# A change to a kernel

A Trainium2 kernel in raw Bass. Each change is traced through the code before it is run; then its result is given, and at the end why.

## The inputs

From the reference program:

~~~python
D_MODEL = 2048
BATCH = 1
SEQ = 256
DEPTH = 2
HEAD_DIM = 128
MIX_WIDTH = 2048
Q_BLOCK = 128
ROPE_THETA = 10000.0
EPS = 1e-6
MASKED = -1e30
FORCED = 1e9
NSA_HEADS = 8
NSA_KV_GROUPS = 2
NSA_CMP_LEN = 32
NSA_CMP_STRIDE = 16
NSA_CMP_HIDDEN = 256
NSA_SEL_LEN = 64
NSA_SEL_TOPN = 16
NSA_WINDOW = 512
DIFF_HEADS = 4
DIFF_QK_DIM = 64
DIFF_V_DIM = 128
DSA_HEADS = 12
DSA_KV_HEADS = 4
IDX_HEADS = 16
IDX_DIM = 64
DSA_TOPK_MAX = 256
MEM_HEADS = 4
MEM_LEN = 256
EVEN_SPLITS = (
    NSA_HEADS * HEAD_DIM,
    6 * NSA_KV_GROUPS * HEAD_DIM,
    NSA_HEADS * 3,
    NSA_HEADS * HEAD_DIM,
    DIFF_HEADS * 2 * DIFF_QK_DIM,
    DIFF_HEADS * 2 * DIFF_QK_DIM,
    DIFF_HEADS * DIFF_V_DIM,
    DIFF_HEADS * DIFF_V_DIM,
    MEM_HEADS * HEAD_DIM,
    MEM_HEADS * HEAD_DIM,
)
EVEN_IN = sum(EVEN_SPLITS)
ODD_IN = sum(ODD_SPLITS)
DEPTH_2 = 1
POOL_WIDTH = 1024
POOL_WINDOWS = (2, 4, 8, 16)
POOL_GROUPS = len(POOL_WINDOWS)
POOL_GROUP = POOL_WIDTH // POOL_GROUPS
def setup_inputs(seed=0):
    out = dict(first_inputs(seed))
    for name, value in second_inputs(seed + 1).items():
        if name != "x":
            out[name + "_2"] = value
    return out
def setup_inputs(seed=0):
    import zlib
    import numpy as np
    out = dict(_drawn_inputs(seed))
    spreads = {}
    factors = {'norm_gain': 3.049,
     'mem_norm_gain': 8.0,
     'mem_qk_gain': 8.0,
     'nsa_qk_gain': 8.0,
     'diff_qk_gain': 5.539,
     'diff_lambda': 7.103,
     'diff_subln_gain': 6.381,
     'dsa_qk_gain': 8.0,
     'g_mix_2': 4.806,
     'g_cross_2': 8.0,
     'g_mem_2': 8.0,
     'g_ffn_2': 64.0,
     'g_final_2': 7.839}
    for name, (base, spread) in spreads.items():
        noise = np.random.default_rng([zlib.crc32(name.encode()), seed]).standard_normal(out[name].shape)
        drawn = base * np.exp(spread * noise) if base else spread * noise
        out[name] = __import__('jax').numpy.asarray(drawn.astype(out[name].dtype))
    for name, factor in factors.items():
        out[name] = (out[name] * factor).astype(out[name].dtype)
    return out
~~~

## The kernel

This version passes the check below. Parts that the changes do not touch are left out, as marked.

~~~python
import math
from contextlib import ExitStack
import concourse.bass as bass
from concourse import mybir
import numpy as np
F32 = mybir.dt.float32
F32R = mybir.dt.float32r
BF16 = mybir.dt.bfloat16
I32 = mybir.dt.int32
U32 = mybir.dt.uint32
ALU = mybir.AluOpType
ACT = mybir.ActivationFunctionType
AX = mybir.AxisListType.X
P = 128
D = 2048
S = 256
NT = S // P
KC = D // P
DH = 128
EPS = 1e-6
MASKED = -1e30
# ... lines 22 to 31 stand in the diff
    f = np.float32
    out = {}
    out["ident"] = np.eye(P, dtype=f)
# ... lines 35 to 60 left out
    for g, w in enumerate((2, 4, 8, 16)):
        for i in range(S):
            n = min(i + 1, w)
# ... lines 64 to 69 stand in the diff
class Item:
    def __init__(self, src, shape):
        self.src, self.shape = src, shape
# ... lines 73 to 76 left out
def build_in(nc, A, out, ctx):
    def sb(name, shape, dt=F32):
        return ctx.enter_context(nc.sbuf_tensor(name, shape, dt))
    def sem(name):
        return ctx.enter_context(nc.semaphore(name))
    ps = ctx.enter_context(nc.psum_tensor("ps", [P, 8, 512], F32))
    sb("to_2048", [P, 480])
    x = sb("x", [P, NT, D])
    hT = sb("hT", [P, KC, 2, S], F32R)
    hT_hi, hT_lo = hT[:, :, 0], hT[:, :, 1]
# ... lines 87 to 94 stand in the diff
    identb = sb("identb", [P, P], BF16)
    causal = sb("causal", [P, NT, S], BF16)
    mask2 = sb("mask2", [P, NT, S], BF16)
    gains = sb("gains", [P, 7, KC])
    small = sb("small", [P, 256])
    def W(off, *shape):
        n = int(np.prod(shape))
        assert off + n <= WORK, (off, shape)
        v = work[:, off:off + n]
        if len(shape) == 2:
            v = v.rearrange("p (a b) -> p a b", a=shape[0])
        elif len(shape) == 3:
            v = v.rearrange("p (a b c) -> p a b c", a=shape[0], b=shape[1])
        return v
# ... lines 109 to 112 left out
    evac_act = sem("evac_act")
# ... lines 114 to 146 left out
    bank_done = sem("bank_done")
# ... lines 148 to 150 left out
    kept = sem("kept")
    gates_out = [sem(f"gates_out{b}") for b in range(2)]
# ... lines 153 to 158 stand in the diff
    fin_in = sem("fin_in")
    fin_sum = sem("fin_sum")
    fin_var = sem("fin_var")
    fin_sd = sem("fin_sd")
    dve_out = sem("dve_out")
# ... lines 164 to 166 left out
    gelu_done = sem("gelu_done")
    sums_done = sem("sums_done")
# ... lines 169 to 182 left out
    gate_ready = sem("gate_ready")
    gate_used = sem("gate_used")
    c_hi_done = sem("c_hi_done")
    c_lo_done = sem("c_lo_done")
    kv_out = sem("kv_out")
    out_done = sem("out_done")
    act_out = sem("act_out")
# ... lines 190 to 192 left out
        def __init__(self, w, c0, c1, dst, step=COLS, order=(0, 1, 2, 3)):
# ... lines 194 to 206 left out
    class OutGemm:
# ... lines 208 to 216 left out
        def part(self, p):
# ... lines 218 to 237 left out
    def part(name, k):
# ... lines 239 to 278 left out
    pq_act0, pq_dve0 = evacs[-1]
# ... lines 280 to 284 left out
    QTR = 32
    PARTS = E1 // QTR
    order = [("U", 0), ("U", 1)]
    for q in range(PARTS):
        order.append(("V", q))
        if q + 2 < PARTS:
            order.append(("U", q + 2))
# ... lines 292 to 297 stand in the diff
        def __init__(self, blocks, split=False, dve_only=False):
            self.first, self.blocks, self.split = len(turn_counts) - 1, blocks, split
            for b, (_, outs) in enumerate(blocks):
# ... lines 301 to 308 left out
    def head_turn(srcs, dst, scale=None):
# ... lines 310 to 315 left out
    def row_turn(src, gain, quarters=(0, 1, 2, 3), shift=0):
# ... lines 317 to 441 left out
    plan["y3"] = row_turn(Y, None, (0,))
    plan["x4"] = row_turn(Y, G_FFN)
# ... lines 444 to 469 stand in the diff
    V16 = W(12288, NT, 16, 16)
    I16F = W(12800, NT, 16, 16)
# ... lines 472 to 476 left out
    KEYS = W(16128, NT, 3, P)
    SKN = W(16896, 2, P)
    MXK = W(16896, NT, 8)
    I16U = W(17152, NT * 16, 16).bitcast(U32)
# ... lines 481 to 494 stand in the diff
    @block.sync
    def _(sp):
        for c, landing in ((0, mem_half), (D // 2, mem_in)):
            for t in range(NT):
                sp.dma_start(Y[:, t, c:c + D // 2], A["mem"][t * P:(t + 1) * P, c:c + D // 2]).then_inc(landing, 16)
# ... lines 500 to 521 left out
        for t in range(NT):
            sp.wait_ge(dve_out, t + 1)
# ... lines 524 to 585 left out
    def _(pe):
# ... lines 587 to 657 left out
        def out_part(g, p, rows=None, ahead=0, turning=None, side=None):
# ... lines 659 to 908 left out
        for _ in range(3):
# ... lines 910 to 927 left out
        for r, _ in enumerate(attend_steps(plan["as"])):
# ... lines 929 to 961 left out
        out_part(g_out2, 1, rows="y2", ahead=2, turning=("mem2", (3, 5, 6)))
# ... lines 963 to 975 left out
        for j in range(4):
            n = 4 * co_first + j
            pe.wait_ge(lo_done, n + 1)
            for t in range(NT):
# ... lines 980 to 982 left out
                for k in range(4):
                    hi, lo = hT_hi[:, k, t * P:(t + 1) * P], hT_lo[:, k, t * P:(t + 1) * P]
                    wh, wl = w_hi[:, n % RAW, k * 512:(k + 1) * 512], w_lo[:, n % RAW, k * 512:(k + 1) * 512]
# ... lines 986 to 1010 left out
        for g in range(4):
            if g >= 2:
                pe.wait_ge(evac_act, pq_act0 + g - 1)
                pe.wait_ge(evac_dve, pq_dve0 + g - 1)
            for j in range(4):
# ... lines 1016 to 1019 left out
                for k in range(4):
                    for c in range(4):
# ... lines 1022 to 1024 left out
                        last = j == 3 and k == 3
                        kc = 4 * j + k
                        pe.matmul(o, w_hi[:, n % RAW, a:a + P], hT_hi[:, kc], start=first, stop=False,
                                  skip_group_check=True)
                        pe.matmul(o, w_hi[:, n % RAW, a:a + P], hT_lo[:, kc], start=False, stop=False,
                                  skip_group_check=True)
                        mm = pe.matmul(o, w_lo[:, n % RAW, a:a + P], hT_hi[:, kc], start=False, stop=last,
                                       skip_group_check=True)
# ... lines 1033 to 1040 left out
        st.meet()
        def activations(i, s, q):
# ... lines 1043 to 1065 stand in the diff
            b = s % 2
            pe.wait_ge(rows_ready, 4 * i + n)
            pe.wait_ge(hot_ready, 4 * i + n)
            pe.wait_ge(kept, 4 * i + n)
            for k in range(TG):
                o = ps[:, 2 + 2 * b + k // 4, (k % 4) * E1:(k % 4 + 1) * E1]
                for n in range(3):
                    mm = pe.matmul(o, hot_r[:, b, k // 2, :, k % 2], hot_g[:, b, k // 2, n, :, k % 2],
                                   start=n == 0, stop=n == 2)
            mm.then_inc(gate_ready, 1)
        def outputs(i, s, q, first, last):
            pe.wait_ge(lo_done, 4 * i + (v_first[q] + s + 1))
# ... lines 1078 to 1096 stand in the diff
        with pe.Fori(0, LOOPS) as i:
            for s in range(RAW):
                activations(i, s, 0)
# ... lines 1100 to 1114 stand in the diff
            with pe.Fori(1, LOOPS - 1) as i:
                for s in range(RAW):
                    outputs(i, s, q, False, False)
            for s in range(RAW):
                outputs(LOOPS - 1, s, q, False, s == RAW - 1)
            if q < LASTU:
                pe.wait_ge(flushed, 2 * q + 2)
# ... lines 1122 to 1127 stand in the diff
    def sm(a, n=1):
        return small[:, a:a + n]
    def hv(ap, h):
        return ap.rearrange("p (h d) -> p h d", h=h)
    def head_jobs(t, c0, n, dh, g, scale=1.0, rope=True, step=None):
        step = step or n
# ... lines 1134 to 1150 left out
    def _(act):
# ... lines 1152 to 1155 left out
        def load(dst, src):
            act.dma_start(dst, src).then_inc(late_in, 16)
            late[0] += 16
        def loaded():
            act.wait_ge(late_in, late[0])
        def split(q, s, size):
            act.wait_ge(landed[s], 16 * q + 16)
            act.activation(w_hi[:, s, 0:size], raw[:, s, 0:size], ACT.Copy).then_inc(hi_done, 1)
# ... lines 1164 to 1168 left out
        def ahead(n, last=False):
# ... lines 1170 to 1203 left out
        def out_part(g, p, rows=None, fore=0, turning=None, side=None):
# ... lines 1205 to 1228 left out
        def turn_steps(T):
            for b, (srcs, outs) in enumerate(T.blocks):
                n = T.first + b
                if T.split:
                    act.wait_ge(turn_ready, n + 1)
                    for hi, lo, (c0, c1), gain in outs:
                        act.activation(hi, ps[:, 4 + n % 4, c0:c1], ACT.Copy,
                                       scale=1.0 if gain is None else gain).then_inc(turn_act, 1)
# ... lines 1237 to 1566 left out
        for r, _ in enumerate(attend_steps(plan["as"])):
# ... lines 1568 to 1600 left out
        for c in range(8):
            act.wait_ge(mix_ready, c // 2 + 1)
            act.activation(hT_hi[:, c], ps[:, 4 + c // 2, (c % 2) * S:(c % 2 + 1) * S], ACT.Copy,
                           scale=sm(176 + c)).then_inc(mix_hi, 1)
# ... lines 1605 to 1609 left out
        out_part(g_out2, 1, rows="y2", fore=2, turning=("mem2", (3, 5, 6)))
# ... lines 1611 to 1620 left out
        st.meet()
# ... lines 1622 to 1627 stand in the diff
            act.wait_ge(evac_dve, co_dve0 + j + 1)
            for t in range(NT):
                act.activation(Y[:, t, j * 512:(j + 1) * 512], x[:, t, j * 512:(j + 1) * 512], ACT.Square,
                               accum_out=sm(SQUARES + 4 * t + j)).then_inc(quarter_sq, 1)
# ... lines 1632 to 1640 left out
        act.activation(sm(NSD, 2), sm(NSUM, 2), ACT.Sqrt).then_inc(norm_sd, 1)
# ... lines 1642 to 1651 left out
        def pq_evac(g):
            act.wait_ge(item_used, 4 * (pq_first + g) + 4)
            act.activation(PQT[:, 4 * g:4 * g + 2], ps[:, 2 * (g % 2), :].rearrange("p (a t) -> p a t", a=2),
                           ACT.Copy).then_inc(evac_act, 1)
        def take_scores(g):
            act.wait_ge(key_ready, 2 * g + 1)
            act.activation(SC[:, 0, 4 * g:4 * g + 4], ps[:, 4 + 2 * g % 4, :].rearrange("p (a t) -> p a t", a=4),
                           ACT.Copy).then_inc(key_act, 1)
# ... lines 1660 to 1672 left out
        act.drain().then_inc(gelu_done, 2)
        st.meet()
        def activate(i, s, q):
            c = CTS[q % 2][:, bass.ds(4 * i + s, 1)].rearrange("p a t -> p (a t)")
            if q > 0:
                act.wait_ge(sums_done, 4 * i + ((q - 1) * QTR + s + 3))
# ... lines 1679 to 1685 stand in the diff
            act.wait_ge(gate_used, 4 * i + (s + 3))
            act.wait_ge(gates_out[s % 2], 32 * i + 16 * (s // 2 + 1))
            act.activation(STAGE[:, s % 2].rearrange("p (e t) -> p e t", t=TG),
                           ps[:, 2 + 2 * (s % 2):4 + 2 * (s % 2), :].rearrange("p a (t e) -> p e (a t)", t=TG // 2)[:, QTR:E1],
                           ACT.Copy).then_inc(kept, 1)
            act.wait_ge(kept, 4 * i + (s + 3))
            act.dma_start(gates_kept[:, :, bass.ds(4 * i + s, 1)].rearrange("p q a x -> p (q a) x"),
                          STAGE[:, s % 2].rearrange("p (q x) -> p q x", q=KEPT)).then_inc(gates_out[s % 2], 16)
        def fetch(q, k):
            if 0 <= k < PIECES:
                a, b = k * STEPS // PIECES, (k + 1) * STEPS // PIECES
                act.dma_start(GBUF[:, a:b].rearrange("p a e t -> p (a e t)"),
                              gates_kept[:, q - 1, a:b].rearrange("p a x -> p (a x)")).then_inc(gates_in, 16)
        def high(i, s, q):
            if not isinstance(i, int) or 4 * i + s >= 2 or q > LASTU:
# ... lines 1701 to 1727 stand in the diff
        settle()
# ... lines 1729 to 1731 left out
        act.drain().then_inc(kept, 2)
        for b in range(2):
            act.drain().then_inc(gates_out[b], 16)
        u_part(1)
        for q in range(PARTS):
            def v_step(i, s, last=False):
                if not (last and s == 3):
                    high(i + (s + 1) // 4, (s + 1) % 4, q)
                elif q == LASTU:
                    high(0, 0, q + 1)
                if not (last and s >= 2 and q == PARTS - 1):
# ... lines 1743 to 1748 stand in the diff
                        if i + s == 0 and q == 0:
                            for b in range(2):
                                act.wait_ge(gates_out[b], 16 + 16 * STEPS // 2)
                        if i + s == 0 and q == 1:
                            act.wait_ge(weighed, PIECES + QTR)
# ... lines 1754 to 1758 left out
                if q == 0:
                    act.wait_ge(weighed, PIECES)
# ... lines 1761 to 1764 left out
            else:
                for s in range(RAW):
                    v_step(0, s)
                with act.Fori(1, LOOPS - 1) as i:
                    for s in range(RAW):
                        v_step(i, s)
            for s in range(RAW):
# ... lines 1772 to 1800 stand in the diff
        done = st.done
# ... lines 1802 to 1804 left out
        def split(q, s, size):
            dve.wait_ge(hi_done, 4 * q + (s + 1))
            dve.tensor_tensor(w_lo[:, s, 0:size], raw[:, s, 0:size], w_hi[:, s, 0:size].bitcast(F32),
                              ALU.subtract).then_inc(lo_done, 1)
# ... lines 1809 to 1813 left out
        def ahead(n, last=False):
# ... lines 1815 to 1851 left out
        def out_part(g, p, rows=None, fore=0, turning=None, side=None):
# ... lines 1853 to 1970 left out
        def rotate_steps(src, dst, n, dh, C, Sn, r=None, rows=P, ta=TA, tb=TB_):
# ... lines 1972 to 2357 left out
        for r, _ in enumerate(attend_steps(plan["as"])):
# ... lines 2359 to 2394 left out
        out_part(g_out2, 1, rows="y2", fore=2, turning=("mem2", (3, 5, 6)))
# ... lines 2396 to 2495 left out
        for g in range(4):
            for j in range(4):
                ahead(4 * (pq_first + g) + j, g == 3 and j == 3)
                if g + j == 0:
                    turn_pair("x4")
                if g == 0 and j == 2:
# ... lines 2502 to 2507 stand in the diff
                    next(choosing)
                    next(choosing)
# ... lines 2510 to 2512 left out
        LOOPS = QTR // RAW
        def u_split(i, s, q):
            split(i + (u_first[q] // 4 + (s + 2) // 4), (s + 2) % 4, 2048)
# ... lines 2516 to 2521 left out
        for _ in choosing:
# ... lines 2523 to 2532 left out
        dve.drain().then_inc(sums_done, 1)
        turn(plan["keys"])
# ... lines 2535 to 2543 stand in the diff
            dve.tensor_tensor(hot_r[:, s % 2], IOTA_B.unsqueeze(1).broadcast_to([P, TP, P, 2]),
                              E1B[:, pairs].unsqueeze(2).broadcast_to([P, TP, P, 2]), ALU.is_equal
                              ).then_inc(rows_ready, 1)
            dve.wait_ge(hv_ready, 4 * i + (s + 1))
            dve.tensor_tensor(hot_g[:, s % 2], hot_e[:, s % 2].unsqueeze(2).broadcast_to([P, TP, 3, E1, 2]),
                              GATES[:, pairs].unsqueeze(3).broadcast_to([P, TP, 3, E1, 2]), ALU.mult
                              ).then_inc(hot_ready, 1)
        def weigh(i, s):
            dve.wait_ge(gate_ready, 4 * i + (s + 3))
            c = CTS[0][:, :, bass.ds(4 * TG * i + TG * s, TG)]
            dve.tensor_tensor(c, c, ps[:, 2 + 2 * (s % 2):4 + 2 * (s % 2), :].rearrange(
                "p a (t e) -> p e (a t)", t=TG // 2)[:, 0:QTR], ALU.mult).then_inc(gate_used, 1)
        def weigh_four(i, s):
            c = CTS[1][:, bass.ds(16 * i + 4 * s, 4)].rearrange("p a (n t) -> p a n t", t=TG)
            dve.tensor_tensor(c, c, GBUF[:, :, bass.ds(16 * i + 4 * s, 4)].rearrange("p n a t -> p a n t"), ALU.mult
                              ).then_inc(weighed, 1)
        def weigh_item(i, s, q):
            dve.wait_ge(gelu_done, 4 * i + (2 + QTR * q + s + 1))
            c = CTS[q % 2][:, bass.ds(4 * i + s, 1)].rearrange("p a (n t) -> p (a n) t", t=TG)
            dve.tensor_tensor(c, c, GBUF[:, :, bass.ds(4 * i + s, 1)].rearrange("p n a t -> p (n a) t"), ALU.mult
                              ).then_inc(weighed, 1)
# ... lines 2565 to 2617 stand in the diff
        done(dve.tensor_tensor(REST2[:, 1], REST2[:, 0], GATES[:, :, 1], ALU.subtract))
        done(dve.tensor_copy(GATES[:, :, 2], REST2[:, 1]))
        weave()
        for q in range(PARTS):
            def v_step(i, s, last=False):
                if not (last and s == 3):
                    low_c(i + (s + 1) // 4, (s + 1) % 4, q)
                elif q == LASTU:
# ... lines 2626 to 2655 stand in the diff
                return dve.tensor_tensor(xs, xs, ps[:, b, :], ALU.add)
            if q < LASTU:
                for b in range(2):
                    bank_ends(b).then_inc(flushed, 1)
                split(LOOPS - 1 + v_first[q] // 4 + 1, 1, 2048)
                u_part(q + 2)
        def variance(t):
            dve.wait_ge(fin_sum, 4 * t + 4)
            done(dve.tensor_reduce(sm(136 + t), sm(128 + 4 * t, 4), AX, ALU.add))
            dve.tensor_scalar(sm(136 + t), sm(136 + t), 1.0 / D, EPS, ALU.mult, ALU.add).then_inc(fin_var, 1)
# ... lines 2666 to 2693 stand in the diff
    a["pool_scale_2"] = c(a["pool_scale_2"].reshape(8, P).T)
# ... lines 2695 to 2699 left out
    def cut(w, step=COLS):
        rows, width = w.shape
# ... lines 2702 to 2711 left out
    for c0, c1, step in ((EM, EVEN_IN, COLS), (EB, EM, COLS), (EA_KV, EA_G, COLS), (0, EA_KV, COLS), (EA_G, EB, STEP_GZ)):
        a[f"even_w.{c0}"] = cut(w[:, c0:c1], step)
    w = a.pop("odd_w_in")[0]
    for c0, c1, step in ((OM, ODD_IN, COLS), (OI, OZ, STEP_CI), (0, OI, COLS), (OZ, OM, COLS)):
        a[f"odd_w.{c0}"] = cut(w[:, c0:c1], step)
    for k in ("w_in_2", "w_out_2", "w_ck_2", "w_cv_2", "w_cq_2"):
        a[f"{k}.0"] = cut(a.pop(k)[0])
# ... lines 2719 to 2724 stand in the diff
    arrays, aps = {}, {}
# ... lines 2726 to 2733 left out
~~~

## The check

Each version is built for the chip and then run in the instruction-level simulator with its race detector on. The run must end, and the outputs must be finite and agree with the reference within bounds. A version can fail by a data race, a semaphore race, a deadlock, NaN or inf, wrong values, a read of memory that it has not written, or a refusal by the build. The simulator fills memory that was never written with NaN and refuses most reads of bytes that still belong to an earlier tile.

## Change 1, to the kernel above

~~~diff
--- before.py
+++ after.py
@@ -22,10 +22,13 @@
 TAKEN = -3e38
 RAW = 4
 RAW_AT = 4096 + 4 * (NT * D + KC * 2 * S)
+GAPS_AT = 4096 + 4 * NT * D
 COLS = 512
 STEP_GZ, STEP_CI = 352, 368
 N_CMP, CMP_STRIDE, CMP_LEN, CMP_HID = 15, 16, 32, 256
 E1 = 128
+SG = 64
+SD = S - SG
 EA_KV, EA_G, EA_Z, EB, EM, EVEN_IN = 1024, 2560, 2584, 3608, 5656, 6680
 OI, OZ, OM, ODD_IN = 2560, 3664, 5200, 6224
 def tables():
@@ -64,6 +67,11 @@
             pool[i - n + 1:i + 1, g, i] = f(1.0) / f(n)
             pool[i, g, i] -= f(1.0)
     out["pool"] = np.ascontiguousarray(pool.reshape(NT, P, 4, S).transpose(1, 0, 2, 3))
+    pairs = np.zeros((P, 2, P), f)
+    for i in range(P):
+        pairs[i, 0, i % SG] = 1.0
+        pairs[i, 1, SG + i % SG] = 1.0
+    out["pairs"] = pairs
     out["iota"] = np.tile(np.arange(P, dtype=f)[None], (P, 1))
     return out
 CONSTS = tables()
@@ -87,8 +95,9 @@
     w_lo = sb("w_lo", [P, RAW, 2048], F32R)
     w_hi = sb("w_hi", [P, RAW, 2048], F32R)
     raw = nc.alloc_sbuf_tensor_at("raw", [P, RAW, 2048], F32, offset=RAW_AT)
-    c_hi = sb("c_hi", [P, 2, S], F32R)
-    c_lo = sb("c_lo", [P, 2, S], F32R)
+    gaps = nc.alloc_sbuf_tensor_at("gaps", [P, KC, 2, S], F32, offset=GAPS_AT)
+    c_parts = sb("c_parts", [P, 2, 2, S], F32R)
+    c_hi, c_lo = c_parts[:, 0], c_parts[:, 1]
     WORK = 24928
     work = sb("work", [P, WORK])
     ident = sb("ident", [P, P])
@@ -153,6 +162,17 @@
     gates_in = sem("gates_in")
     weighed = sem("weighed")
     fin_add = sem("fin_add")
+    h_ready = sem("h_ready")
+    h_in = sem("h_in")
+    y_set = sem("y_set")
+    picked = sem("picked")
+    pick_in = sem("pick_in")
+    row_in = [sem(f"row_in{b}") for b in range(2)]
+    row_used = sem("row_used")
+    row_gelu = sem("row_gelu")
+    row_c = sem("row_c")
+    joined = sem("joined")
+    fin_g = sem("fin_g")
     fin_mul = sem("fin_mul")
     fin_r = sem("fin_r")
     x_in = sem("x_in")
@@ -292,6 +312,7 @@
     u_first = [n_static + QTR * order.index(("U", q)) for q in range(PARTS)]
     v_first = [n_static + QTR * order.index(("V", q)) for q in range(PARTS)]
     LASTU = PARTS - 2
+    END_BANKS = (4, 5, 6, 7, 0, 1, 2, 3)
     c_first = [QTR * q for q in range(PARTS)]
     turn_counts = [(0, 0)]
     class Turn:
@@ -444,26 +465,31 @@
     SQUARES = 192
     TG = 8
     STEPS = S // TG
-    CTS = [W(QTR * S * q, QTR, S) for q in range(2)]
-    E1T = W(19936, S)
-    E2T = W(20192, S)
-    GT = W(20448, S)
-    IOTA = W(20704, P)
+    STEPS = SD // TG
+    CTS = [W(QTR * SD * q, QTR, SD) for q in range(2)]
+    E1T = W(20064, S)
+    E2T = W(20320, S)
+    GT = W(20576, S)
     def WB(off, *shape):
         return W(off, int(np.prod(shape)) // 2).bitcast(BF16)
     TP = TG // 2
-    hot_r = WB(16384, 2, TP, P, 2).rearrange("p (b u r j) -> p b u r j", b=2, u=TP, j=2)
-    hot_e = WB(17408, 2, TP, E1, 2).rearrange("p (b u e j) -> p b u e j", b=2, u=TP, j=2)
-    hot_g = WB(18432, 2, TP, 3, E1, 2).rearrange("p (b u n e j) -> p b u n e j", b=2, u=TP, n=3, j=2)
-    GATES = WB(21504, S // 2, 3, 2).rearrange("p (u n j) -> p u n j", n=3, j=2)
-    E1B, E2B = [WB(21888 + 128 * k, S // 2, 2).rearrange("p (u j) -> p u j", j=2) for k in range(2)]
-    IOTA_B = WB(22144, P, 2).rearrange("p (r j) -> p r j", j=2)
-    REST = W(22272, 2, S)
+    hot_r = WB(12288, 2, TP, P, 2).rearrange("p (b u r j) -> p b u r j", b=2, u=TP, j=2)
+    hot_e = WB(13312, 2, TP, E1, 2).rearrange("p (b u e j) -> p b u e j", b=2, u=TP, j=2)
+    hot_g = WB(14336, 2, TP, 3, E1, 2).rearrange("p (b u n e j) -> p b u n e j", b=2, u=TP, n=3, j=2)
+    GATES = WB(17408, SD // 2, 3, 2).rearrange("p (u n j) -> p u n j", n=3, j=2)
+    E1B, E2B = [WB(17696 + 96 * k, SD // 2, 2).rearrange("p (u j) -> p u j", j=2) for k in range(2)]
+    IOTA_B = WB(17888, P, 2).rearrange("p (r j) -> p r j", j=2)
+    REST = W(18016, 2, SD)
     KEPT = PARTS - 1
     PIECES = 8
-    STAGE = W(22784, 2, KEPT * QTR * TG)
-    GBUF = W(16384, STEPS, QTR, TG)
+    STAGE = W(18528, 2, KEPT * QTR * TG)
+    GBUF = W(12288, STEPS, QTR, TG)
     gates_kept = nc.dram_tensor("gates_kept", (P, KEPT, STEPS, QTR * TG), F32, kind="Internal").ap()
+    ROWS = [W(22880, D), W(18432, D)]
+    HROW, GROW = W(20832, D), W(22880, D)
+    YSUM = gaps[:, :, :, SD:S].rearrange("p k n t -> p (k n) t")
+    N_U, N_ROWS = P * SG // P, 2 * P * SG // P
+    PAIRS = W(20480, 2, P)
     PQT = W(0, KC, S)
     SKT = W(4096, 2, P)
     SC = W(8192, NT, 16, P)
@@ -481,14 +507,16 @@
     CI16U = W(17664, 3, NT * 8, 16).bitcast(U32)
     plan["sk"] = Turn([([SKN[:, j] for j in range(2)], [(SKT, (0, P), (0, 2 * P), None)])])
     plan["keys"] = Turn([([KEYS[:, t, 0] for t in range(NT)] + [KEYS[:, t, 1] for t in range(NT)],
-                          [(W(19936, 2 * S), (0, P), (0, 2 * S), None)]),
+                          [(W(20064, 2 * S), (0, P), (0, 2 * S), None)]),
                          ([KEYS[:, t, 2] for t in range(NT)], [(GT, (0, P), (0, S), None)])])
     mk_kept = nc.dram_tensor("mk_kept", (P, 4, S), F32, kind="Internal").ap()
     mv_kept = nc.dram_tensor("mv_kept", (P, NT, 512), F32, kind="Internal").ap()
     gsm = sb("gsm", [P, 4, P])
+    IOTA = gsm[:, 3]
+    PICKS, PICK_OF, AROW, CROW = gsm[:, 0, 0:SG], gsm[:, 0, SG:P], gsm[:, 1, 0:SG], gsm[:, 1, SG:P]
     LAM = W(11264, 4, 64)
     GFIN = W(16384, D)
-    XG = W(4096, NT, 1024)
+    XG, XG1 = W(4096, 1024), W(8192, D)
     posi = sb("posi", [P, NT], I32)
     inv2 = sb("inv2", [P, 16])
     block = ctx.enter_context(nc.Block())
@@ -1043,23 +1071,23 @@
             pe.wait_ge(lo_done, 4 * i + (u_first[q] + s + 1))
             if q > 0:
                 pe.wait_ge(sums_done, 4 * i + ((q - 1) * QTR + s + 1))
+                both_parts = ps[:, s % 2, 0:2 * SD].rearrange("p (n t) -> p n t", n=2)
                 for k0 in range(0, KC, 2):
                     for k in (k0, k0 + 1):
-                        pe.matmul(ps[:, s % 2, :], w_hi[:, s, k * P:(k + 1) * P],
-                                  hT[:, k].rearrange("p n t -> p (n t)"), start=(k == 0), stop=False,
-                                  skip_group_check=True)
+                        pe.matmul(both_parts, w_hi[:, s, k * P:(k + 1) * P], hT[:, k, :, 0:SD], start=(k == 0),
+                                  stop=False, skip_group_check=True)
                     for k in (k0, k0 + 1):
-                        mm = pe.matmul(ps[:, s % 2, 0:S], w_lo[:, s, k * P:(k + 1) * P], hT_hi[:, k], start=False,
-                                       stop=(k == KC - 1), skip_group_check=True)
+                        mm = pe.matmul(ps[:, s % 2, 0:SD], w_lo[:, s, k * P:(k + 1) * P], hT_hi[:, k, 0:SD],
+                                       start=False, stop=(k == KC - 1), skip_group_check=True)
                 mm.then_inc(item_used, 1)
                 return
             pe.wait_ge(gelu_done, 4 * i + (s + 1))
-            o = ps[:, s % 2, 0:S]
+            o = ps[:, s % 2, 0:SD]
             for k in range(KC):
                 wh, wl = w_hi[:, s, k * P:(k + 1) * P], w_lo[:, s, k * P:(k + 1) * P]
-                pe.matmul(o, wh, hT_hi[:, k], start=(k == 0), stop=False)
-                pe.matmul(o, wh, hT_lo[:, k], start=False, stop=False)
-                mm = pe.matmul(o, wl, hT_hi[:, k], start=False, stop=(k == KC - 1))
+                pe.matmul(o, wh, hT_hi[:, k, 0:SD], start=(k == 0), stop=False)
+                pe.matmul(o, wh, hT_lo[:, k, 0:SD], start=False, stop=False)
+                mm = pe.matmul(o, wl, hT_hi[:, k, 0:SD], start=False, stop=(k == KC - 1))
             mm.then_inc(item_used, 1)
         def dense(i, s):
             n = s + 1
@@ -1078,19 +1106,26 @@
             pe.wait_ge(c_lo_done, 4 * i + (c_first[q] + s + 1))
             fresh = range(8) if q == 0 else range(2) if q <= LASTU else ()
             ends = range(2) if q < LASTU else range(8) if q > LASTU else ()
-            for b in (2, 3, 4, 5, 6, 7, 0, 1) if first else range(8):
+            banks = (2, 3, 4, 5, 6, 7, 0, 1) if first else END_BANKS if last and q > LASTU else range(8)
+            for b in banks:
                 if first and b == 2 and q == 0:
-                    pe.wait_ge(kept, 2 + QTR)
+                    pe.wait_ge(kept, 2 + STEPS)
                 if first and b == 0 and q <= LASTU:
                     pe.wait_ge(sums_done, 2 + QTR * (q + 1))
-                t, n = b // 4, b % 4
+                n = b % 4
                 o = ps[:, b, :]
-                ch, cl = c_hi[:, s % 2, t * P:(t + 1) * P], c_lo[:, s % 2, t * P:(t + 1) * P]
                 wh, wl = w_hi[:, s, n * 512:(n + 1) * 512], w_lo[:, s, n * 512:(n + 1) * 512]
-                pe.matmul(o, ch, wh, start=first and b in fresh, stop=False, skip_group_check=True)
-                pe.matmul(o, ch, wl, start=False, stop=False, skip_group_check=True)
-                mm = pe.matmul(o, cl, wh, start=False, stop=last and b in ends, skip_group_check=True)
-                if last and b < 7 and b in ends:
+                begins, ends_ = first and b in fresh, last and b in ends
+                if b < 4:
+                    ch, cl = c_hi[:, s % 2, 0:P], c_lo[:, s % 2, 0:P]
+                    pe.matmul(o, ch, wh, start=begins, stop=False, skip_group_check=True)
+                    pe.matmul(o, ch, wl, start=False, stop=False, skip_group_check=True)
+                    mm = pe.matmul(o, cl, wh, start=False, stop=ends_, skip_group_check=True)
+                else:
+                    c2 = c_parts[:, :, s % 2, P:SD]
+                    pe.matmul(o, c2, wh, start=begins, stop=False, skip_group_check=True)
+                    mm = pe.matmul(o, c2, wl, start=False, stop=ends_, skip_group_check=True)
+                if ends_ and b != banks[-1]:
                     mm.then_inc(bank_done, 1)
             mm.then_inc(item_used, 1)
         LOOPS = QTR // RAW
@@ -1100,15 +1135,13 @@
         st.take()
         turn(plan["keys"])
         pe.drain().then_inc(gate_ready, 2)
-        with pe.Fori(0, LOOPS - 1) as i:
+        with pe.Fori(0, STEPS // RAW) as i:
             for s in range(RAW):
                 activations(i, s, 1)
                 dense(i, s)
-        for s in range(RAW - 1):
-            activations(LOOPS - 1, s, 1)
-            dense(LOOPS - 1, s)
-        dense(LOOPS - 1, RAW - 1)
-        activations(LOOPS - 1, RAW - 1, 1)
+        with pe.Fori(STEPS // RAW, LOOPS) as i:
+            for s in range(RAW):
+                activations(i, s, 1)
         for q in range(PARTS):
             for s in range(RAW):
                 outputs(0, s, q, s == 0, False)
@@ -1122,6 +1155,13 @@
                 with pe.Fori(0, LOOPS) as i:
                     for s in range(RAW):
                         activations(i, s, q + 2)
+        pe.wait_ge(fin_in, 32)
+        pe.wait_ge(row_used, N_ROWS)
+        for n in range(4):
+            pe.wait_ge(fin_add, n + 1)
+            pe.matmul(ps[:, 4 + n, :], PAIRS[:, 0], x[:, 1, n * 512:(n + 1) * 512], start=True, stop=False)
+            pe.matmul(ps[:, 4 + n, :].rearrange("p (a t) -> p a t", t=SG), PAIRS[:, 1], YSUM[:, 8 * n:8 * n + 8],
+                      start=False, stop=True).then_inc(joined, 1)
     NSUM, NSD, NR = 186, 188, 190
     SS, RR, NEG, RSUM, RINV, LAMC, M8 = 0, 64, 132, 140, 148, 156, 168
     ANG_R, ANG_CS = W(18528, NT, 2, 16), W(19648 + 32, NT, 2, 16)
@@ -1622,6 +1662,7 @@
         turn(plan["y3"])
         st.meet()
         load(IOTA, A["iota"])
+        load(GROW, A["ffn_row"].partition_broadcast(P))
         for j in range(2):
             load(SKN[:, j], A["sub_keys"][j])
         def squared(j):
@@ -1679,7 +1720,7 @@
                 act.activation(c, c, ACT.Gelu_apprx_tanh).then_inc(gelu_done, 1)
                 return
             act.wait_ge(item_used, 4 * i + (u_first[q] + s + 1))
-            act.activation(c, ps[:, s % 2, 0:S], ACT.Gelu_apprx_tanh).then_inc(gelu_done, 1)
+            act.activation(c, ps[:, s % 2, 0:SD], ACT.Gelu_apprx_tanh).then_inc(gelu_done, 1)
         def u_split(i, s, q):
             split(i + (u_first[q] // 4 + (s + 2) // 4), (s + 2) % 4, 2048)
         def keep(i, s):
@@ -1701,27 +1742,32 @@
                 act.wait_ge(item_used, 4 * i + (v_first[q] + s - 1))
             if q > LASTU and isinstance(i, int) and i + s == 0:
                 act.wait_ge(weighed, PIECES + 2 * QTR)
-            act.activation(c_hi[:, s % 2], CTS[q % 2][:, bass.ds(4 * i + s, 1)].rearrange("p a t -> p (a t)"),
+            if q == 0 and isinstance(i, int) and i + s == 0:
+                act.wait_ge(gate_used, 2 + STEPS)
+            act.activation(c_hi[:, s % 2, 0:SD], CTS[q % 2][:, bass.ds(4 * i + s, 1)].rearrange("p a t -> p (a t)"),
                            ACT.Copy).then_inc(c_hi_done, 1)
         def u_part(q):
-            with act.Fori(0, LOOPS - 1) as i:
+            if q == PARTS - 1:
+                act.wait_ge(row_used, N_U)
+                act.activation(CROW, AROW, ACT.Gelu_apprx_tanh).then_inc(row_gelu, 1)
+            if q == 1:
+                with act.Fori(0, STEPS // RAW) as i:
+                    for s in range(RAW):
+                        u_split(i, s, q)
+                        activate(i, s, q)
+                        keep(i, s)
+            with act.Fori(STEPS // RAW if q == 1 else 0, LOOPS - 1) as i:
                 for s in range(RAW):
                     u_split(i, s, q)
                     activate(i, s, q)
-                    if q == 1:
-                        keep(i, s)
             for s in range(RAW):
                 if q == 0 and s == RAW - 2:
                     st.pair()
                     act.activation(SC16, SC16, ACT.Exp)
                 u_split(LOOPS - 1, s, q)
                 if q > 0 and s == RAW - 1:
-                    if q == 1:
-                        keep(LOOPS - 1, s)
                     high(0, 0, q - 1)
                 activate(LOOPS - 1, s, q)
-                if q == 1 and s < RAW - 1:
-                    keep(LOOPS - 1, s)
                 if q == 0 and s == RAW - 2:
                     st.pair()
         LOOPS = QTR // RAW
@@ -1743,6 +1789,7 @@
                     split(i + (v_first[q] // 4 + (s + 2) // 4), (s + 2) % 4, 2048)
             if q > LASTU:
                 act.dma_start(GFIN, A["g_final_2"].partition_broadcast(P)).then_inc(fin_in, 16)
+                act.dma_start(PAIRS, A["pairs"]).then_inc(fin_in, 16)
             if q < LASTU:
                 for i in range(3):
                     for s in range(RAW):
@@ -1772,29 +1819,60 @@
                 v_step(LOOPS - 1, s, True)
             if q < LASTU:
                 u_part(q + 2)
-        act.activation(sm(144), sm(145), ACT.Sqrt)
-        for t in range(NT):
-            for b in range(4 * t, 4 * t + 4):
-                act.wait_ge(fin_add, b + 1)
-                act.activation(W(512 * b, 512), x[:, t, (b % 4) * 512:(b % 4 + 1) * 512], ACT.Square,
-                               accum_out=sm(128 + b)).then_inc(fin_sum, 1)
+        def root(t):
             act.wait_ge(fin_var, t + 1)
             act.activation(sm(138 + t), sm(136 + t), ACT.Sqrt).then_inc(fin_sd, 1)
-        for t in range(NT):
+        def left(t, src):
             act.wait_ge(fin_r, t + 1)
-            act.wait_ge(fin_mul, 2 * t + 2)
-            act.activation(x[:, t, 0:1024], XG[:, t], ACT.Copy, scale=sm(136 + t)).then_inc(act_out, 1)
+            act.activation(x[:, t, 0:1024], src, ACT.Copy, scale=sm(136 + t)).then_inc(act_out, 1)
             act.wait_ge(act_out, t + 1)
             act.dma_start(out[0, t * P:(t + 1) * P, 0:1024], x[:, t, 0:1024]).then_inc(out_done, 16)
+        def joined_square(n):
+            act.wait_ge(joined, n + 1)
+            act.activation(W(512 * (4 + n), 512), ps[:, 4 + n, :], ACT.Square, accum_out=sm(132 + n)).then_inc(fin_sum, 1)
+        act.activation(sm(144), sm(145), ACT.Sqrt)
+        for b in range(4):
+            act.wait_ge(fin_add, 4 + b + 1)
+            act.activation(W(512 * b, 512), x[:, 0, b * 512:(b + 1) * 512], ACT.Square, accum_out=sm(128 + b)
+                           ).then_inc(fin_sum, 1)
+        joined_square(0)
+        root(0)
+        joined_square(1)
+        act.wait_ge(fin_mul, 2)
+        left(0, XG)
+        joined_square(2)
+        joined_square(3)
+        root(1)
+        act.wait_ge(fin_g, 2)
+        left(1, XG1[:, 0:1024])
         act.wait_ge(out_done, 64)
     @block.gpsimd
     def _(pool):
-        pool.wait_ge(fin_in, 16)
-        for t in range(NT):
-            for b in range(4 * t, 4 * t + 2):
-                pool.wait_ge(fin_add, b + 1)
-                piece = slice((b % 4) * 512, (b % 4 + 1) * 512)
-                pool.tensor_tensor(XG[:, t, piece], x[:, t, piece], GFIN[:, piece], ALU.mult).then_inc(fin_mul, 1)
+        pool.wait_ge(h_ready, 1)
+        pool.dma_start(HROW[0:SG], HROW[SG:P]).then_inc(h_in, 16)
+        pool.wait_ge(evac_act, pq_act0 + 4)
+        pool.tensor_copy(YSUM[SG:P], x[SG:P, 1].rearrange("p (a t) -> p a t", t=SG)).then_inc(y_set, 1)
+        pool.memset(YSUM[0:SG], 0.0).then_inc(y_set, 1)
+        pool.wait_ge(y_set, 2)
+        pool.memset(x[SG:P, 1], 0.0).then_inc(y_set, 1)
+        pool.wait_ge(picked, 2)
+        pool.dma_start(gsm[0:SG, 0], gsm[SG:P, 2]).then_inc(pick_in, 16)
+        pool.wait_ge(pick_in, 16)
+        for n in range(N_ROWS):
+            if n == 1:
+                for b in range(2):
+                    pool.wait_ge(gates_out[b], 16 + 16 * STEPS // 2)
+            if n >= 2:
+                pool.wait_ge(row_used, n - 1)
+            k = n % N_U
+            pool.indirect_dma_start(ROWS[n % 2], None, A["w_u_rows"] if n < N_U else A["w_v_2"][0],
+                                    bass.IndirectOffsetOnAxis(ap=PICKS[:, k:k + 1].bitcast(U32), axis=0)
+                                    ).then_inc(row_in[n % 2], 16)
+        pool.wait_ge(fin_in, 32)
+        for b in range(2):
+            pool.wait_ge(fin_add, 4 + b + 1)
+            piece = slice(b * 512, (b + 1) * 512)
+            pool.tensor_tensor(XG[:, piece], x[:, 0, piece], GFIN[:, piece], ALU.mult).then_inc(fin_mul, 1)
     @block.vector
     def _(dve):
         st = Steps(dve, dve_step)
@@ -2502,6 +2580,9 @@
                     turn(plan["sk"])
                 if j == 1 and g > 0:
                     pq_evac(g - 1)
+                if g == 0 and j == 3:
+                    dve.scalar_tensor_tensor(out=HROW[SG:P], in0=x[SG:P, 1], scalar=sm(NR + 1)[SG:P], in1=GROW[SG:P],
+                                             op0=ALU.mult, op1=ALU.mult).then_inc(h_ready, 1)
                 if j == 2 and g > 0:
                     take_scores(g - 1)
                 elif g > 1 or j > 2 and g > 0:
@@ -2535,9 +2616,10 @@
         dve.drain().then_inc(gate_used, 2)
         u_split(LOOPS - 1, RAW - 1, 0)
         st.pair()
-        def hots(i, s):
-            dve.wait_ge(gate_ready, 4 * i + (s + 1))
-            pairs = bass.ds(4 * TP * i + TP * s, TP)
+        def hots(m):
+            i, s = m // RAW, m % RAW
+            dve.wait_ge(gate_ready, m + 1)
+            pairs = slice(TP * m, TP * m + TP)
             dve.tensor_tensor(hot_e[:, s % 2], IOTA_B.unsqueeze(1).broadcast_to([P, TP, E1, 2]),
                               E2B[:, pairs].unsqueeze(2).broadcast_to([P, TP, E1, 2]), ALU.is_equal
                               ).then_inc(hv_ready, 1)
@@ -2565,53 +2647,70 @@
         def add_halves(i, s, q):
             dve.wait_ge(item_used, 4 * i + (u_first[q] + s + 1))
             dve.tensor_reduce(CTS[q % 2][:, bass.ds(4 * i + s, 1)].rearrange("p a t -> p (a t)"),
-                              ps[:, s % 2, :].rearrange("p (n t) -> p t n", n=2), AX, ALU.add).then_inc(sums_done, 1)
+                              ps[:, s % 2, 0:2 * SD].rearrange("p (n t) -> p t n", n=2), AX, ALU.add
+                              ).then_inc(sums_done, 1)
         def low_c(i, s, q):
             dve.wait_ge(c_hi_done, 4 * i + (c_first[q] + s + 1))
-            dve.tensor_tensor(c_lo[:, s % 2], CTS[q % 2][:, bass.ds(4 * i + s, 1)].rearrange("p a t -> p (a t)"),
-                              c_hi[:, s % 2].bitcast(F32), ALU.subtract).then_inc(c_lo_done, 1)
+            dve.tensor_tensor(c_lo[:, s % 2, 0:SD], CTS[q % 2][:, bass.ds(4 * i + s, 1)].rearrange("p a t -> p (a t)"),
+                              c_hi[:, s % 2, 0:SD].bitcast(F32), ALU.subtract).then_inc(c_lo_done, 1)
+        def rows():
+            dve.wait_ge(h_in, 16)
+            for n in range(N_U):
+                dve.wait_ge(row_in[n % 2], 16 * (n // 2 + 1))
+                dve.tensor_tensor_reduce(ROWS[n % 2], ROWS[n % 2], HROW, 1.0, 0.0, ALU.mult, ALU.add,
+                                         AROW[:, n:n + 1]).then_inc(row_used, 1)
+                yield
+            dve.wait_ge(row_gelu, 1)
+            dve.tensor_tensor(CROW, CROW, PICK_OF, ALU.mult).then_inc(row_c, 1)
+            dve.wait_ge(row_c, 1)
+            dve.wait_ge(y_set, 3)
+            for n in range(N_U, N_ROWS):
+                dve.wait_ge(row_in[n % 2], 16 * (n // 2 + 1))
+                dve.wait_ge(row_used, n)
+                dve.scalar_tensor_tensor(out=YSUM, in0=ROWS[n % 2].rearrange("p (a t) -> p a t", t=SG),
+                                         scalar=CROW[:, n - N_U:n - N_U + 1], in1=YSUM, op0=ALU.mult, op1=ALU.add
+                                         ).then_inc(row_used, 1)
+                yield
+        rowing = rows()
+        ROW_SHARE = {("V", 0): 24, ("U", 2): 16, ("V", 1): 24, ("U", 3): 16, ("V", 2): 26, ("V", 3): 22}
+        def take_rows(part, m):
+            n, of = ROW_SHARE[part], QTR - 2
+            for _ in range(min(m + 1, of) * n // of - min(m, of) * n // of):
+                next(rowing)
         def weave():
-            def step(i, s, last=False):
-                ends = last and s == RAW - 1
-                if not ends:
-                    hots(i + (s + 1) // RAW, (s + 1) % RAW)
+            hots(0)
+            for m in range(QTR):
+                i, s = m // RAW, m % RAW
+                if m + 1 < STEPS:
+                    hots(m + 1)
                 u_split(i, s, 1)
-                if ends:
-                    weigh(i, s)
+                if m == QTR - 1:
                     low_c(0, 0, 0)
                 add_halves(i, s, 1)
-                if not ends:
+                if m < STEPS:
                     weigh(i, s)
-            hots(0, 0)
-            with dve.Fori(0, LOOPS - 1) as i:
-                for s in range(RAW):
-                    step(i, s)
-            for s in range(RAW):
-                step(LOOPS - 1, s, True)
         def u_part(q):
-            def step(i, s, last=False):
+            dve.wait_ge(gates_in, 16 * PIECES * q)
+            for m in range(QTR):
+                i, s = m // RAW, m % RAW
                 u_split(i, s, q)
-                if last and s == RAW - 1:
+                if m == QTR - 1:
                     low_c(0, 0, q - 1)
                 add_halves(i, s, q)
-                if s > 0:
-                    weigh_item(i, s - 1, q)
-                elif not isinstance(i, int) or i > 0:
-                    weigh_item(i - 1, RAW - 1, q)
-            dve.wait_ge(gates_in, 16 * PIECES * q)
-            for s in range(RAW):
-                step(0, s)
-            with dve.Fori(1, LOOPS - 1) as i:
-                for s in range(RAW):
-                    step(i, s)
-            for s in range(RAW):
-                step(LOOPS - 1, s, True)
+                if m > 0:
+                    weigh_item((m - 1) // RAW, (m - 1) % RAW, q)
+                take_rows(("U", q), m)
             weigh_item(LOOPS - 1, RAW - 1, q)
         dve.drain().then_inc(sums_done, 1)
+        dve.scalar_tensor_tensor(out=gsm[SG:P, 0:3:2, 0:SG].bitcast(U32),
+                                 in0=KEYS[SG:P, 1, 0].rearrange("p (a k) -> p a k", a=2), scalar=float(E1),
+                                 in1=KEYS[SG:P, 1, 1].rearrange("p (a k) -> p a k", a=2), op0=ALU.mult, op1=ALU.add
+                                 ).then_inc(picked, 1)
+        dve.tensor_copy(gsm[SG:P, 0:3:2, SG:P], KEYS[SG:P, 1, 2].rearrange("p (a k) -> p a k", a=2)).then_inc(picked, 1)
         dve.tensor_copy(IOTA_B, IOTA.unsqueeze(2).broadcast_to([P, P, 2]))
-        dve.tensor_copy(E1B, E1T.rearrange("p (u j) -> p u j", j=2))
-        dve.tensor_copy(E2B, E2T.rearrange("p (u j) -> p u j", j=2))
-        GT2, REST2 = GT.rearrange("p (u j) -> p u j", j=2), REST.rearrange("p k (u j) -> p k u j", j=2)
+        dve.tensor_copy(E1B, E1T[:, 0:SD].rearrange("p (u j) -> p u j", j=2))
+        dve.tensor_copy(E2B, E2T[:, 0:SD].rearrange("p (u j) -> p u j", j=2))
+        GT2, REST2 = GT[:, 0:SD].rearrange("p (u j) -> p u j", j=2), REST.rearrange("p k (u j) -> p k u j", j=2)
         done(dve.tensor_copy(GATES[:, :, 0], GT2))
         done(dve.tensor_tensor(REST2[:, 0], GT2, GATES[:, :, 0], ALU.subtract))
         done(dve.tensor_copy(GATES[:, :, 1], REST2[:, 0]))
@@ -2626,30 +2725,18 @@
                     low_c(0, 0, q + 1)
                 if not (last and (s >= 2 and q == PARTS - 1 or s == 3 and q != LASTU)):
                     split(i + (v_first[q] // 4 + (s + 2) // 4), (s + 2) % 4, 2048)
-            for s in range(RAW):
-                v_step(0, s)
-            if q == 0:
-                with dve.Fori(1, 3) as i:
-                    for s in range(RAW):
-                        v_step(i, s)
-                dve.wait_ge(gates_in, 16 * PIECES)
-                dve.wait_ge(gelu_done, 2 + 2 * QTR)
-                with dve.Fori(0, 2) as i:
-                    for s in range(RAW):
-                        v_step(i + 3, s)
-                        weigh_four(i, s)
-                with dve.Fori(5, LOOPS - 1) as i:
-                    for s in range(RAW):
-                        v_step(i, s)
-            else:
-                with dve.Fori(1, LOOPS - 1) as i:
-                    for s in range(RAW):
-                        v_step(i, s)
-            for s in range(RAW):
-                v_step(LOOPS - 1, s, True)
+            for m in range(QTR):
+                i, s = m // RAW, m % RAW
+                v_step(i, s, i == LOOPS - 1)
+                if q == 0 and 3 <= i < 5:
+                    if m == 3 * RAW:
+                        dve.wait_ge(gates_in, 16 * PIECES)
+                        dve.wait_ge(gelu_done, 2 + 2 * QTR)
+                    weigh_four(i - 3, s)
+                take_rows(("V", q), m)
             def bank_ends(b):
-                if b < 7:
-                    dve.wait_ge(bank_done, 2 * min(q, LASTU) + b + 1)
+                if b != END_BANKS[-1]:
+                    dve.wait_ge(bank_done, 2 * q + b + 1 if q < LASTU else 2 * LASTU + END_BANKS.index(b) + 1)
                 else:
                     dve.wait_ge(item_used, v_first[q] + QTR)
                 xs = x[:, b // 4, (b % 4) * 512:(b % 4 + 1) * 512]
@@ -2666,28 +2753,35 @@
         def inverse(t):
             dve.wait_ge(fin_sd, t + 1)
             dve.reciprocal(sm(136 + t), sm(138 + t)).then_inc(fin_r, 1)
-        def scaled(t):
-            dve.wait_ge(fin_r, t + 1)
-            dve.scalar_tensor_tensor(out=x[:, t, 1024:2048], in0=x[:, t, 1024:2048], scalar=sm(136 + t),
-                                     in1=GFIN[:, 1024:2048], op0=ALU.mult, op1=ALU.mult).then_inc(dve_out, 1)
-        for b in range(5):
+        def joined_gain(n):
+            dve.wait_ge(joined, n + 1)
+            dve.tensor_tensor(XG1[:, n * 512:(n + 1) * 512], ps[:, 4 + n, :], GFIN[:, n * 512:(n + 1) * 512], ALU.mult
+                              ).then_inc(fin_g, 1)
+        dve.wait_ge(y_set, 3)
+        for n, b in enumerate(END_BANKS):
             bank_ends(b).then_inc(fin_add, 1)
+        dve.wait_ge(fin_in, 32)
+        joined_gain(0)
         variance(0)
-        bank_ends(5).then_inc(fin_add, 1)
+        joined_gain(1)
         inverse(0)
-        for b in range(6, 8):
-            bank_ends(b).then_inc(fin_add, 1)
-        dve.wait_ge(fin_in, 16)
         dve.wait_ge(fin_add, 8)
-        scaled(0)
+        dve.wait_ge(fin_r, 1)
+        dve.scalar_tensor_tensor(out=x[:, 0, 1024:2048], in0=x[:, 0, 1024:2048], scalar=sm(136),
+                                 in1=GFIN[:, 1024:2048], op0=ALU.mult, op1=ALU.mult).then_inc(dve_out, 1)
+        joined_gain(2)
+        joined_gain(3)
         variance(1)
         inverse(1)
-        scaled(1)
+        dve.wait_ge(fin_r, 2)
+        dve.wait_ge(fin_g, 4)
+        dve.tensor_scalar(x[:, 1, 1024:2048], XG1[:, 1024:2048], sm(137), None, ALU.mult).then_inc(dve_out, 1)
 def kernel(**inputs):
     from concourse import bacc as _bacc
     from concourse.bass_utils import run_bass_kernel_spmd as _run
     c = np.ascontiguousarray
     a = {k: np.asarray(v) for k, v in inputs.items()}
+    a["ffn_row"] = c(a["g_ffn_2"][0])
     rows = [a.pop("mem_norm_gain")[None], a.pop("norm_gain")] + [
         a.pop(k) for k in ("g_mix_2", "g_mem_2", "g_cross_2", "g_ffn_2")]
     a["gains"] = c(np.concatenate(rows).reshape(7, KC, P).transpose(2, 0, 1))
@@ -2719,6 +2813,7 @@
     a["w_co_2"] = cut(a["w_co_2"][0]).reshape(4, P, 2048)
     a["w_pq_2"] = cut(a["w_pq_2"][0]).reshape(4, 4, P, 2048)
     a["cmp_w1"] = c(a.pop("nsa_cmp_w1")[0].reshape(2, 4, 8, P, CMP_HID).transpose(0, 1, 3, 2, 4)).reshape(2, 4, P, 2048)
+    a["w_u_rows"] = c(a["w_u_2"][0])
     a["w_u_t"] = c(a.pop("w_u_2")[0].reshape(E1, E1, KC, P).transpose(1, 3, 2, 0)).reshape(E1, P, KC * E1)
     a.update(CONSTS)
     nc = _bacc.Bacc("TRN2", target_bir_lowering=False, num_devices=1, dynamic_dma_scratch_size=2048)
~~~

### Trace

1. Hunks in order.
 - Constants: GAPS_AT, SG=64, SD=192, a `pairs` table.
 - Tensors: `gaps` laid over hT; c_hi and c_lo become views of `c_parts`.
 - Eleven semaphore names are new (`row_in` is a pair); END_BANKS; work offsets; IOTA, PICKS, AROW and CROW in `gsm`.
 - PE: 192 dense tokens, 24 gate steps, banks 4-7 fed by `c2`, a closing `joined` matmul pair per bank.
 - ACT: GROW load, shortened keep loop, row gelu, new tail.
 - Pool: row copies, 128 indirect gathers, two tail products.
 - DVE: HROW, picks, rows, unrolled loops, new tail.
 - Host: `ffn_row`, `w_u_rows`.

2. Work offsets. CTS is 2 x 6144 words, ending at 12288. hot_r, hot_e and hot_g run 12288-17408, GATES to 17696, E1B/E2B to 17888, IOTA_B to 18016, REST to 18400. STAGE is 2*3*32*8 = 1536 words, 18528-20064; E1T, E2T and GT follow to 20832. HROW is 20832-22880 and GROW 22880-24928, exactly WORK. GBUF is 24*32*8 = 6144 words, ending at 18432 where ROWS[1] begins. All fit. Y's own offset is on a left-out line, so HROW and GROW against Y cannot be settled.

3. Does YSUM destroy live hT? It covers columns 192:256 of both parts. The query matmuls read all 256, but Pool first waits `evac_act, pq_act0 + 4`, the evacuation of the fourth group. Later dense matmuls read `0:SD`. `h_ready` and `y_set` 2 precede the memset of x[64:128,1], so HROW and the copy have read it. Closed.

4. Arithmetic of the last 64 tokens. `c2` is [P,2,64]: output partitions 0-63 take the hi part, 64-127 the lo part. `PAIRS[:,0]` adds rows m and m+64 of x[:,1]; `PAIRS[:,1]` adds the YSUM halves into output rows 64-127. YSUM starts as residual in its upper half and zero below, and x[64:128,1] was zeroed, so the residual counts once. The pick index is key0*128+key1, matching `w_u_2` reshaped (E1,E1,...), where key0 selects the column of an item and key1 the item. Closed.

5. Gate pipeline. `gate_ready` starts at 2. hots(0) needs 1; hots(12) needs 13, so dense 10 has released its slot; hots(23) needs 24. weigh(23) needs 26. keep(23), i=5 and s=3, needs gate_used 26 and gates_out 192, the drain plus eleven earlier copies on that slot. `kept` reaches 26, which PE's first output trip awaits. The first `high` of q=0 waits gate_used 26, reached before DVE's low_c at m=31. No cycle.

6. Rows. Shares 24+16+24 give 64 = N_U before U3, so ACT's `row_used, N_U` is met. The rest, 16+26+22, make 128. Gather n=2 waits row_used 1, gather 127 waits 126, so each row_in increment follows consumption of the slot's previous row. Gather 1 into ROWS[1], which covers STAGE and E1T, waits both gates_out at 16+192. PICKS is complete after picked 2 and pick_in 16. Closed.

7. Bank counts. For q=0,1 banks 0 and 1 increment bank_done, giving 4. For q=3 the order is 4,5,6,7,0,1,2,3; seven increment and bank 3 uses item_used. DVE waits 4+index+1. These agree. PE rewrites bank 4+n after `fin_add, n + 1`, which is the END_BANKS order, so DVE's read is over.

8. GFIN and PAIRS. Both loads add 16 to `fin_in`, and PE, Pool and DVE all wait 32. GFIN overwrites GBUF after ACT's `weighed, PIECES + 2 * QTR`. PAIRS at 20480-20736 misses ROWS[1] and HROW. Closed.

9. SBUF at the tail. XG at 4096-5120 and XG1 at 8192-10240 avoid the square scratch 0-4096. ACT overwrites x[:,1,0:1024] after `fin_g, 2`, which implies joined 2; DVE overwrites the other half after joined 4. The in-place product on x[:,0,1024:] follows fin_r 1, hence all four squares. Closed.

10. PSUM at the tail. ACT runs `act.wait_ge(joined, n + 1)` and then reads `ps[:, 4 + n, :]` for the Square. DVE runs `dve.wait_ge(joined, n + 1)` and then reads the same `ps[:, 4 + n, :]` for XG1. Does anything order the two reads? For n=0, DVE increments fin_g after its read, but ACT does not consult fin_g until `left(1, ...)`. ACT's Square increments fin_sum to 5, while DVE's variance(0) asks only for 4. Neither waits for the other.

11. Can bank 5 (n=1) overlap in time? variance(0) raises fin_var, and DVE goes straight to joined_gain(1). ACT, released by fin_var, runs a two-byte-wide root on one column and then joined_square(1). By the VectorE page's costs, a 512-column PSUM read lasts about 630 cycles at 0.96 GHz, so ACT's read begins inside it. Correction: the root is one fp32 column; its width does not alter the point. Bank 7 (n=3) has the same shape: ACT goes from bank 6 to bank 7 on joined alone, as does DVE.

12. Does read against read matter? The Trainium skill's PSUM page states that ScalarE and VectorE reading one bank and quadrant together raise PSUM_COLLISION, and that the readers can get wrong data. Both accesses span all 128 partitions, so every quadrant is shared. Elsewhere in the printed code the engines are kept apart: ACT's keep waits `gate_used`, the DVE's read of the same banks, although keep's activation writes only STAGE.

13. Weighing. Row counts, gate counts, layout and algebra hold as far as printed lines show; Y's offset and the wait for GROW's load remain unseen. The one unclosed place is banks 4-7 at the end, read by ACT and DVE with no order between them. The forecast is a PSUM bank conflict, with the reservation that a detector which ignores pairs of reads would let the version through.

Verdict before the run: it fails with a data race (chance of passing: 42 in 100).

### Result

The version was refused by the build.

~~~text
AssertionError: matmul: the stationary operand (lhsT) lowers to [[1024, 128], [512, 2], [1, 64]], which must be a [K, M] pattern with exactly one free dimension (got 3 dims including the partition dim); slice or rearrange lhsT so its free dims merge (the compiler back end: "RHS AP can only have one free dimension")
  line 84, in build: build_in(nc, A, out, ctx)
  line 613, in build_in: @block.tensor
  line 1147, in _: outputs(0, s, q, s == 0, False)
  line 1126, in outputs: pe.matmul(o, c2, wh, start=begins, stop=False, skip_group_check=True)
~~~

## Trying a fix

Step 4 of the trace passed `c2` as [P,2,64] by its algebra, but not as a stationary operand. The message prints the lowered lhsT as [[1024, 128], [512, 2], [1, 64]]: 128 partitions of 1024 words, then two free dims where one is allowed. `c_parts` is [P, 2, 2, S], so its part index steps 2*256 = 512 words, while `c_parts[:, :, s % 2, P:SD]` takes 64 words per part. A step of 512 cannot merge with a run of 64. The change's new `c2` line set this off. A repair can put the 64 low words directly behind the 64 high ones. Columns `SD:S` of each `c_hi` slot are unused at the printed places, so the low tail can go there and `c_hi[:, s % 2, P:S]` is one run of 128. This keeps two matmuls per bank, which separate half-width stationaries would not. The other printed stationaries, `PAIRS[:, 0]`, `PAIRS[:, 1]` and `hot_r`, have one free dim.

~~~diff
--- before.py
+++ after.py
@@ -1123,5 +1123,5 @@
                     mm = pe.matmul(o, cl, wh, start=False, stop=ends_, skip_group_check=True)
                 else:
-                    c2 = c_parts[:, :, s % 2, P:SD]
+                    c2 = c_hi[:, s % 2, P:S]
                     pe.matmul(o, c2, wh, start=begins, stop=False, skip_group_check=True)
                     mm = pe.matmul(o, c2, wl, start=False, stop=ends_, skip_group_check=True)
@@ -2652,6 +2652,8 @@
         def low_c(i, s, q):
             dve.wait_ge(c_hi_done, 4 * i + (c_first[q] + s + 1))
-            dve.tensor_tensor(c_lo[:, s % 2, 0:SD], CTS[q % 2][:, bass.ds(4 * i + s, 1)].rearrange("p a t -> p (a t)"),
-                              c_hi[:, s % 2, 0:SD].bitcast(F32), ALU.subtract).then_inc(c_lo_done, 1)
+            c = CTS[q % 2][:, bass.ds(4 * i + s, 1)].rearrange("p a t -> p (a t)")
+            dve.tensor_tensor(c_lo[:, s % 2, 0:P], c[:, 0:P], c_hi[:, s % 2, 0:P].bitcast(F32), ALU.subtract)
+            dve.tensor_tensor(c_hi[:, s % 2, SD:S], c[:, P:SD], c_hi[:, s % 2, P:SD].bitcast(F32), ALU.subtract
+                              ).then_inc(c_lo_done, 1)
         def rows():
             dve.wait_ge(h_in, 16)
~~~

The stationary becomes [[1024, 128], [1, 128]], with high parts first, so `PAIRS` still fits. The low tail has the same writer, reader and waits as before, and `high` writes only `0:SD`. `c_lo_done` still rises once per item; the head's subtraction relies on VectorE's in-order completion. The larger risks were hidden by this refusal: the Pool and VectorE blocks had not yet been built, and banks 4 to 7 are read by two engines after `joined`. Chance of passing: 57 in 100.

The patched version failed with a data race.

~~~text
PsumBankConflict: PSUM bank conflict (core 0): Activation READ(ps) and the earlier DVE READ(ps) both use PSUM bank 4, partitions 0-31, and nothing orders them: the earlier instruction is DVE instruction #2500 and engine Activation is only synchronized with DVE instructions through #2499. Two engines may not access one 2048-byte PSUM bank within the same 32-partition quadrant at the same time, reads included and whether or not their bytes overlap (here partitions 0-127 on DVE and 0-127 on Activation): the bank is one single-ported RAM per partition and the hardware does not arbitrate. On trn2 the NEFF runs to completion and NRT reports TRAINIUM_NC_ERROR_TYPE_PSUM_COLLISION (NRT_EXEC_COMPLETED_WITH_ERR, code 1004), a colliding read can return corrupted data and a colliding Activation or DVE write is mostly dropped; measured for every pairing of a PE write, an Activation read or write and a DVE read or write in one block, clean across quadrants and across banks. Order the two with a semaphore wait, or put them on different banks. (neuron-cc's scheduler fences such pairs, in a pass conco
~~~

### A second try, on top of the first

The first fault is gone: the build took `c_hi[:, s % 2, P:S]` and the simulated run reached the tail. What shows now is the second fault, found in steps 10 to 13 of the trace. The message, cut at its end, names Activation READ(ps) against the earlier DVE READ(ps), instruction #2500, on bank 4; Activation is synchronized with DVE only through #2499. These are `joined_square(0)` and `joined_gain(0)`. Both wait for `joined` 1 and read `ps[:, 4, :]`; `fin_g` 1 follows the DVE read, but ACT first waits on `fin_g` just before `left(1, ...)`. Banks 5, 6 and 7 have the same pair, and `fin_g` 2 comes too late there or covers only bank 5. A repair by waits must order each pair. DVE already counts its reads in bank order, so `fin_g` n + 1 before ACT's square n mends all four without a new semaphore.

~~~diff
--- before.py
+++ after.py
@@ -1830,4 +1830,5 @@
         def joined_square(n):
             act.wait_ge(joined, n + 1)
+            act.wait_ge(fin_g, n + 1)
             act.activation(W(512 * (4 + n), 512), ps[:, 4 + n, :], ACT.Square, accum_out=sm(132 + n)).then_inc(fin_sum, 1)
         act.activation(sm(144), sm(145), ACT.Sqrt)
~~~

Each square now starts after DVE's read of its bank. No cycle appears: `joined_gain(0)` needs only PE and `fin_in`; `variance(0)` needs the four squares that ACT issues first; `joined_gain(2)` needs `fin_r` 1, which follows `root(0)`; `variance(1)` and its `fin_sum` 8 come after `joined_gain(3)`. The `fin_g` counts 1 to 4 rise on DVE alone. What remains is a wrong value or a race in the last instructions, which the stop may have hidden. Chance of passing: 86 in 100.

The patched version passed the check.

The build accepts the new stationary, and with ACT ordered after DVE on banks 4-7 the last run ends race-free with values in bounds, in simulation only and not on a chip. The patch cures both faults. It keeps two matmuls per bank, splits the low subtraction into two instructions, and gives up the overlap of ACT's square with DVE's product on one bank, which may not overlap anyway.

## Why change 1 failed

The rule that decides the refusal comes from the message: a stationary operand is a [K, M] pattern with exactly one free dimension. Before the change each one here took its columns from a single slice, such as `c_hi[:, s % 2, t * P:(t + 1) * P]`, so the layout of the two parts did not matter.

The second fault falls under the rule of the Trainium skill's PSUM page: ScalarE and VectorE may not access one bank and quadrant at once, reads included. Before the change the closing squares and products read `x` in SBUF, so no PSUM bank was shared there.

On a chip. The build refuses this version, so no program exists and nothing reaches a chip.

The trace in hindsight. Step 4 wrote "`c2` is [P,2,64]: output partitions 0-63 take the hi part, 64-127 the lo part", checked the arithmetic, and closed. It never asked whether the two free dimensions merge. The other new patterned operands, such as `both_parts` and `hT[:, k, :, 0:SD]`, are outputs and moving operands, so they were no evidence for `c2`.

Steps 10 to 12 hold, and the run after the first patch bore them out: it stopped at ACT's and DVE's reads of bank 4. The verdict of a data race thus named a real fault, but the build refused the version before it could run.

To carry over. When a change gives a matmul a stationary operand of a new pattern, such as two slices packed into one, write out its [step, count] pairs from the tensor's declared shape and check that the free dimensions merge into one.
